# A change to a kernel

A Trainium2 kernel in raw Bass. Each change is traced through the code before it is run; then its result is given, and at the end why.

## The inputs

From the reference program:

~~~python
D_MODEL = 1024
BATCH = 1
SEQ = 512
DEPTH = 4
N_MIXERS = 3
EXPAND = 2
D_INNER = EXPAND * D_MODEL
POOL_WINDOWS = (2, 4, 8, 16)
N_POOL_GROUPS = len(POOL_WINDOWS)
POOL_GROUP = D_INNER // N_POOL_GROUPS
CONV_WIDTH = 3
N_HEADS = 16
QK_NOPE_DIM = 128
QK_ROPE_DIM = 64
V_HEAD_DIM = D_INNER // N_HEADS
Q_LORA_RANK = 384
KV_LORA_RANK = 256
MLA_IN_DIM = Q_LORA_RANK + KV_LORA_RANK + QK_ROPE_DIM + D_INNER
ATTN_SCALE = (QK_NOPE_DIM + QK_ROPE_DIM) ** -0.5
ROPE_BASE = 10000.0
Q_BLOCK = 128
NORM_EPS = 1e-6
MAX_POS_OFFSET = 1024
N_POOL = (DEPTH + 2) // 3
N_CONV = (DEPTH + 1) // 3
N_MLA = DEPTH // 3
DEPTH_2 = 2
CHUNK = 64
EPS = 1e-6
ROPE_THETA = 10000.0
SB_HEAD_DIM = 64
SB_WIDTH = D_MODEL // 2
SB_HEADS = SB_WIDTH // SB_HEAD_DIM
DF_HEAD_DIM = 64
DF_WIDTH = D_MODEL - SB_WIDTH
DF_HEADS = DF_WIDTH // (2 * DF_HEAD_DIM)
MIX_WIDTH = SB_WIDTH + DF_WIDTH
PROJ_WIDTH = 3 * SB_WIDTH + 3 * DF_WIDTH
D_FF = 4 * D_MODEL
_drawn_inputs = setup_inputs
def setup_inputs(seed=0):
    out = dict(first_inputs(seed))
    for name, value in second_inputs(seed + 1).items():
        if name != "x":
            out[name + "_2"] = value
    return out
def setup_inputs(seed=0):
    import zlib
    import numpy as np
    out = dict(_drawn_inputs(seed))
    spreads = {}
    factors = {'pool_scale': 3.173,
     'mla_norm': 8.0,
     'mla_q_norm': 8.0,
     'mla_kv_norm': 8.0,
     'attn_norm_2': 4.046,
     'subln_norm_2': 7.638,
     'lam_q2_2': 8.0,
     'mlp_norm_2': 3.677,
     'final_norm_2': 2.827}
    for name, (base, spread) in spreads.items():
        noise = np.random.default_rng([zlib.crc32(name.encode()), seed]).standard_normal(out[name].shape)
        drawn = base * np.exp(spread * noise) if base else spread * noise
        out[name] = __import__('jax').numpy.asarray(drawn.astype(out[name].dtype))
    for name, factor in factors.items():
        out[name] = (out[name] * factor).astype(out[name].dtype)
    return out
~~~

## The kernel

This version passes the check below. Parts that the changes do not touch are left out, as marked.

~~~python
import itertools
import math
from contextlib import ExitStack
import numpy as np
import concourse.bass as bass
from concourse import mybir
F32 = mybir.dt.float32
F32R = mybir.dt.float32r
I32 = mybir.dt.int32
ALU = mybir.AluOpType
ACT = mybir.ActivationFunctionType
AXX = mybir.AxisListType.X
S = 512
# ... lines 14 to 41 left out
KOFF = (0, 512, 896, 1152)
# ... lines 43 to 70 left out
        self.do = handle
        self.sems = sems
        self.past = {}
    def wait_ge(self, name, value):
        if value > self.past.get(name, 0):
            self.past[name] = value
            self.do.wait_ge(self.sems[name], value)
# ... lines 78 to 83 left out
    def mark(self, name, *results, by=1):
        self.total[name] += by
        for r in results:
            assert r not in self.value or r[0] in ("accfree", "wfree", "stored"), r
            self.value[r] = (name, self.total[name])
        return self.sems[name], by
    def at(self, *result):
        if self.known is None:
            return "act", 0
        return self.known[result]
def unit_table(D):
    units, index, lows = [], {}, False
    def add(key, src, ncol, dup=False):
# ... lines 97 to 99 left out
    def low(on):
        flips.append((len(units), on))
    def out_units(name, w, rb, first=0):
# ... lines 103 to 150 left out
        qk, v, wo = D[f"qk{l}"], D[f"v{l}"], D[f"wo{l}"]
# ... lines 152 to 172 left out
        for at, now in flips:
# ... lines 174 to 179 left out
    def add(key, i=None):
# ... lines 181 to 244 left out
def program(nc, D, out):
    ctx = ExitStack()
    with ctx:
# ... lines 248 to 252 left out
        YH = [sb(f"yh{i}", S, F32R) for i in range(8)]
        YL = [sb(f"yl{i}", S, F32R) for i in range(8)]
        G = [sb(f"g{i}", S, F32R) for i in range(20)]
# ... lines 256 to 273 left out
        small = sb("small", 64)
# ... lines 275 to 278 left out
        def f(ap):
            return ap.bitcast(F32)
# ... lines 281 to 288 left out
        def sc(base, i, n=1):
            return small[:, base + i:base + i + n]
# ... lines 291 to 296 left out
        def ps(*key):
            return PS[place.get(key, 0)]
        def dqk(h):
            return (((YH[4], YL[4]), (YH[5], YL[5])), ((YH[6], YL[6]), (YH[7], YL[7])),
# ... lines 301 to 307 stand in the diff
        qh, ql, kh, kl = G[12:16]
        RQ = G[16:18]
# ... lines 310 to 322 left out
        LAM, GS = small[:, 60:61], small[:, 61:62]
# ... lines 324 to 331 left out
        def pe_program(handle, c):
# ... lines 333 to 341 left out
            def bank(*key):
                i = ring[0].pop(0)
                ring[0].append(i)
                return use(i, key)
# ... lines 346 to 352 left out
            def gemm8(key, h, l, ready=None, norm=None):
                n = unit[key]
                wh, wl = unit_ready(n)
                b = bank(*key)
                for k in range(8):
# ... lines 358 to 361 left out
                    cc = slice(k * 128, k * 128 + 128)
                    mm = mm3(b[:, :], wh[:, cc], wl[:, cc], h[k][:, :], l[k][:, :], k == 0, k == 7)
                mm.then_inc(*mark("group", ("mm",) + key, ("wfree", n)))
            def xgemm(st, *key, first=False, norm=None):
                gemm8(key, XH, XL, (lambda k: ("xl", st, k)) if first else None, norm)
            def out_proj(name, rb, first=0):
                for m in range(first, 8):
                    gemm8((name, rb, m), YH, YL, (lambda k: ("yl", name, rb, k)) if m == first else None)
            def sum_squares(use):
                b = bank("rs", use)
                pe.wait_ge(*at(*last_square(use)))
                pe.wait_ge(*at("const"))
                pe.do.matmul(b[:, :], ones, ACC[:, :], start=True, stop=True).then_inc(
                    *mark("group", ("mm", "rs", use), ("accfree", use)))
            def row_squares(use, src=None):
                b = bank("rr", use)
# ... lines 378 to 380 left out
                mm.then_inc(*mark("group", ("mm", "rr", use), ("accfree", use)))
            def first_pair(st, keys, rows):
                ns = [unit[key] for key in keys]
                ws = [unit_ready(n) for n in ns]
                bs = [bank(*key) for key in keys]
# ... lines 386 to 391 left out
                for key, n, (wh, wl), b in zip(keys, ns, ws, bs):
# ... lines 393 to 396 left out
                    mm.then_inc(*mark("group", ("mm",) + key, ("wfree", n)))
            def pool_layer(j, st):
                for g in range(4):
# ... lines 400 to 407 left out
                    for i2 in range(2):
                        n = unit["grp", j, g, i2]
                        wh, wl = unit_ready(n)
                        for ii in range(2):
# ... lines 412 to 418 left out
                            mm.then_inc(*mark("group", ("mm", "grp", j, g, 2 * i2 + ii), ("wfree", n)))
# ... lines 420 to 432 left out
            def turn_probs(src, key):
                for kbs, k0, n in TP:
# ... lines 435 to 441 left out
                    mm.then_inc(*mark("group", ("mm", "tp") + key + (kbs[0],)))
            def weigh_v(key, col, PH, PL, VH, VL):
                b = bank("pv", *key)
                for kb in range(4):
                    cc = slice(KOFF[kb], KOFF[kb] + 512 - 128 * kb)
                    mm = mm3(b[:, kb * 128:512], VH(kb, col), VL(kb, col), PH[:, cc], PL[:, cc], kb == 0, kb == 3)
                mm.then_inc(*mark("group", ("mm", "pv") + key))
            def mla_layer():
                def q_up(key, n, cols):
# ... lines 451 to 455 left out
                    mm.then_inc(*mark("group", ("mm",) + key, ("wfree", n)))
                def k_up(h, n, c0):
# ... lines 458 to 462 left out
                    mm.then_inc(*mark("group", ("mm", "kn", h), ("wfree", n)))
# ... lines 464 to 470 left out
                def v_pair(h, halves=range(2)):
                    n = unit["vk", h]
                    wh, wl = unit_ready(n)
                    for half in halves:
# ... lines 475 to 481 left out
                        mm.then_inc(*mark("group", ("mm", "vv", h, half), ("wfree", n)))
# ... lines 483 to 492 left out
                def scores(h):
# ... lines 494 to 501 left out
                    rope(b01[:, 128:384], h, 1).then_inc(*mark("group", ("mm", "sc", h, 16)))
                    rope(b2[:, 0:384], h, 2).then_inc(*mark("group", ("mm", "sc", h, 32)))
                    rope(b3[:, :], h, 3).then_inc(*mark("group", ("mm", "sc", h, 34)))
                def pv(h):
                    pe.wait_ge(*at("ptl", "m", h, 2))
                    pe.wait_ge(*at("vl", h - h % 2, 1))
                    def part(t):
                        return lambda kb, col: t[:, kb * 256 + col:kb * 256 + col + 128]
                    weigh_v(("m", h), (h % 2) * 128, PTH, PTL, part(vh), part(vl))
                def out_part(m, ks):
# ... lines 512 to 518 left out
                    if ks[-1] == 7:
                        mm.then_inc(*mark("group", ("mm", "mo", 1, m), ("wfree", n)))
# ... lines 521 to 564 left out
                pv(14)
# ... lines 566 to 570 left out
                pv(15)
# ... lines 572 to 576 left out
            def second_layer(l):
                st = 4 + 2 * l
                def v_part(which, part, half):
                    n = unit["v", l, which, part, half]
                    wh, wl = unit_ready(n)
                    for tb in range(4):
                        key = ("v", l, which, part, tb // 2)
                        b = bank(*key) if half == 0 and tb % 2 == 0 else ps(*key)
                        o = b[:, (tb % 2) * 256:(tb % 2) * 256 + 256]
                        tc = slice(tb * 128, tb * 128 + 128)
                        for kk in range(4):
                            k = 4 * half + kk
                            if which == 0 and part == 0 and tb == 0:
                                pe.wait_ge(*at("xl", st, k))
                            cc = slice(kk * 256, kk * 256 + 256)
# ... lines 592 to 596 left out
                        if done:
                            mm.then_inc(*mark("group", *done))
                def norms():
# ... lines 600 to 602 left out
                    if l == 0:
                        b = bank("rs", "ob")
                        pe.wait_ge(*at("obsq", 7))
                        pe.do.matmul(b[:, :], ones, OB[:, :], start=True, stop=True).then_inc(
                            *mark("group", ("mm", "rs", "ob")))
# ... lines 608 to 611 left out
                def sb_scores(h):
                    p, e = h // 2, h % 2
                    q_h, q_l, k_h, k_l = sqk(p)
                    rr = slice(64 * e, 64 * e + 64)
# ... lines 616 to 618 left out
                    for n, (kbs, k0, width) in enumerate(GR):
                        b = use(sb_banks[n], ("ss", l, h, kbs[0]))
                        for kb in kbs:
                            o = b[:, KOFF[kb] - k0:KOFF[kb] - k0 + 512 - 128 * kb]
                            kc, qc = slice(kb * 128, kb * 128 + 128), slice(kb * 128, 512)
                            mm3(o, k_h[rr, kc], k_l[rr, kc], q_h[rr, qc], q_l[rr, qc], kb == kbs[0], False)
                    for kbs, k0, width in GR:
                        b = ps("ss", l, h, kbs[0])
                        for kb in kbs:
                            o = b[:, KOFF[kb] - k0:KOFF[kb] - k0 + 128]
                            mm = pe.do.matmul(o, identr[:, :], hidden[:, :], start=False, stop=kb == kbs[-1])
                        mm.then_inc(*mark("group", ("mm", "ss", l, h, kbs[0])))
                def sb_between(h):
                    for n, (kbs, k0, width) in enumerate(GR):
# ... lines 633 to 635 left out
                        for kb in reversed(kbs):
                            for jb in range(kb, 4):
                                lhs = trir if jb == kb else onesr
                                c0 = KOFF[kb] - k0
                                o = b[:, c0 + 128 * (jb - kb):c0 + 512 - 128 * kb]
                                cc = slice(KOFF[jb], KOFF[jb] + 512 - 128 * jb)
                                pe.do.matmul(o, lhs[:, :], SBH[:, cc], start=jb == kb, stop=False)
# ... lines 643 to 654 stand in the diff
                    pe.wait_ge(*at("t1split", l, "dk", h))
                    for qb in DF_QBS[base]:
                        qc, n = slice(qb * 128, qb * 128 + 128), 128 * (qb + 1)
                        c0 = 128 if qb == 1 else 0
                        b0, b1 = [ps("ds", l, h, 0, m) if qb == 1 else bank("ds", l, h, qb, m) for m in range(2)]
                        lo, hi = slice(0, 64), slice(64, 128)
# ... lines 661 to 666 left out
                    mm.then_inc(*mark("group", ("mm", "ds", l, h, base)))
# ... lines 668 to 670 left out
                def df_pv(h):
                    VH, VL = VS[1]
                    pe.wait_ge(*at("ptl", l, h, 2))
                    pe.wait_ge(*at("vsl", l, 1, h // 2, 3))
                    weigh_v((l, "d", h), slice(h * 128, h * 128 + 128), DFH, DFL,
                            lambda kb, col: VH[kb][:, col], lambda kb, col: VL[kb][:, col])
                def df_squares(h):
                    sum_squares(("df", l, h))
                def wo(half, m, parts=(0, 1, 2, 3)):
                    n = unit["wo", l, half, m // 2]
                    wh, wl = unit_ready(n)
                    b = bank("wo", l, half, m) if parts[0] == 0 else ps("wo", l, half, m)
                    for i in parts:
                        k = WO_ROWS[half][i]
                        pe.wait_ge(*at("yl", "wo", l, k))
                        cc = slice(i * 256 + (m % 2) * 128, i * 256 + (m % 2) * 128 + 128)
                        mm = mm3(b[:, :], wh[:, cc], wl[:, cc], YH[k][:, :], YL[k][:, :], i == 0, i == 3)
                    if parts[-1] == 3:
                        mm.then_inc(*mark("group", ("mm", "wo", l, half, m), ("wfree", n)))
# ... lines 690 to 707 left out
                sb_between(5), wo(0, 1), df_squares(2), sb_scores(6), wo(0, 4), df_turn(3), sb_pv(5), df_pv(3)
                wo(0, 5), wo(0, 3)
# ... lines 710 to 717 stand in the diff
                    for i in range(2 if qd == 0 else 0, 8):
                        xgemm(st + 1, "f1", l, qd, i, norm=st + 1 if qd == 0 and i == 3 else None)
# ... lines 720 to 725 left out
            def turn_x(tb, half):
                b = bank("ox", tb, half)
# ... lines 728 to 731 left out
                mm.then_inc(*mark("group", ("mm", "ox", tb, half)))
            def last_product():
                for half in range(2):
                    bs = [bank("ft", half, tb) for tb in range(4)]
                    for kp in range(4):
# ... lines 737 to 741 left out
                        for i, tb in steps:
# ... lines 743 to 745 left out
                            tc, cc = slice(tb * 128, tb * 128 + 128), slice(i * S, i * S + S)
                            mm = mm3(bs[tb][:, :], YH[k][:, tc], YL[k][:, tc], wh[:, cc], wl[:, cc], k == 0, k == 7)
                            if k == 7:
                                done = [("mm", "ft", half, tb)] + ([("wfree", n)] if tb == 3 else [])
                                mm.then_inc(*mark("group", *done))
                        if kp < 3:
                            mm.then_inc(*mark("group", ("wfree", n)))
# ... lines 753 to 771 left out
        def act_program(handle, c):
# ... lines 773 to 793 left out
            def high(dst, src, need, done, scale=None):
                act.wait_ge(*at(*need))
                if scale is None:
                    act.do.activation(dst, src, ACT.Copy).then_inc(*mark("act", done))
                else:
                    act.do.activation(dst, src, ACT.Copy, scale=scale).then_inc(*mark("act", done))
# ... lines 800 to 808 left out
            def root(use, n, log=False):
# ... lines 810 to 818 left out
                if log:
                    dst = own_temp(act, at, "rs", *use[1:])
                    act.wait_ge(*at("root", use))
                    act.do.activation(dst, t, ACT.Exp, scale=-0.5).then_inc(
                        *mark("act", ("rstd", use), ("tfree",) + rt_key(use)))
            def root_rows(use, col):
                b = ps("rr", use)
                act.wait_ge(*at("mm", "rr", use))
                act.do.activation(small[:, col + 4:col + 8], b[:, 0:4], ACT.Sqrt, bias=eps, scale=1.0 / 1024).then_inc(
# ... lines 828 to 879 left out
            def sines():
                for dst, nm in ((SIN, "sin"), (COS, "cos")):
                    act.wait_ge(*at("angle", nm))
                    act.do.activation(dst[:, :], dst[:, :], ACT.Sin).then_inc(*mark("act", (nm,)))
# ... lines 884 to 924 left out
            def mla_layer(done):
# ... lines 926 to 953 left out
                def turned(h):
                    turn_high(PTH, ("m", h), None, ("mm", "pv", "m", h - 1) if h else None)
# ... lines 956 to 960 left out
                def v_high(h):
                    for half in range(2):
                        if h:
                            act.wait_ge(*at("mm", "pv", "m", h - 1))
# ... lines 965 to 1003 left out
                for h in range(1, 15):
                    turned(h - 1)
# ... lines 1006 to 1033 left out
                turned(14)
# ... lines 1035 to 1038 left out
                turned(15)
# ... lines 1040 to 1044 left out
            def between(m):
# ... lines 1046 to 1055 left out
                high(XH[m][:, :], x[m][:, :], ("xf", m), ("xh", 4, m), vcol("attn_norm0", m))
            def second_layer(l, done):
                st = 4 + 2 * l
# ... lines 1059 to 1067 stand in the diff
                        root_rows(st, 0)
                    else:
                        root(4, 1024)
                        root_rows(4, 0)
                def both_norms():
                    if l == 0:
# ... lines 1074 to 1077 left out
                        act.do.activation(small[:, 4:8], small[:, 4:8], ACT.Sqrt, bias=eps, scale=1.0 / 1024).then_inc(
                            *mark("act", ("boths", 1)))
                    act.do.preload_act_table_set("natural_log_exp_and_others")
                def plain(nm, p):
                    dst = sqk(p)[0 if nm == "sq" else 2]
                    if p > 1:
                        act.wait_ge(*at("mm", "ss", l, 2 * p - 3 if p == 2 else 5, 0))
                    high(dst[:, :], temp("pj", l, nm, p), ("pj", l, nm, p), ("plh", l, nm, p))
                def turned(nm, h):
                    swap(l, nm, h, ps(nm, l, h), ("mm", nm, l, h))
                def rot(nm, h):
                    if h == 2:
                        act.wait_ge(*at("mm", "ss", l, 3, 0) if nm == "dq" else at("mm", "ds", l, 0, 16))
                    if h == 3:
                        act.wait_ge(*at("mm", "ds", l, 1, 16))
                    high(dqk(h)[0 if nm == "dq" else 1][0][:, :], temp("t1", l, nm, h), ("t1", l, nm, h),
# ... lines 1094 to 1109 left out
                def keep(h):
                    if h:
                        act.wait_ge(*at("mm", "pv", l, "s", h - 1))
                    for kbs, k0, n in GR:
                        high(SBH[:, k0:k0 + n], SA[:, k0:k0 + n], ("kept", l, h, kbs[0]), ("kph", l, h, kbs[0]))
                def weights_of(h):
                    act.wait_ge(*at("mm", "sb", l, h, 0))
                    for kbs, k0, n in GR:
                        act.wait_ge(*at("logw", l, h, kbs[0]))
# ... lines 1119 to 1130 stand in the diff
                        act.wait_ge(*at("mm", "tp", l, h - 1, 2))
                    blocks = []
                    for qb in qbs:
                        for m in range(2):
                            n = 128 * (qb + 1)
                            src = ps("ds", l, h, 0 if qb == 1 else qb, m)
                            c0 = 128 if qb == 1 else 0
                            blocks.append((src[:, c0:c0 + n], (GA, GB)[m][:, OFF[qb]:OFF[qb] + n]))
                    free = [("psfree", "ds", l, h, qb, m) for qb in qbs if qb != 1 for m in range(2)]
                    exps(blocks, base, 0.125, ("neg", l, h, base)).then_inc(*mark("act", ("exp", l, h, base), *free))
                def df_turn(h):
                    turn_high(DFH, (l, h), None, ("mm", "pv", l, "d", h - 1) if h else None)
                def df_out(h):
                    if h:
                        act.wait_ge(*at("yl", "wo", l, 4 + h - 1))
                    else:
                        act.wait_ge(*at("mm", "rr", "ob") if l == 0 else at("yl", "wo", 0, 7))
                    act.wait_ge(*at("mm", "pv", l, "d", h))
                    act.do.activation(OB[:, :], ps("pv", l, "d", h)[:, :], ACT.Copy).then_inc(
                        *mark("act", ("oc", l, h), ("psfree", "pv", l, "d", h)))
                    square(("df", l, h), 0, OB[:, :], ("oc", l, h))
                def df_root(h):
                    root(("df", l, h), 128, True)
                def df_high(h):
                    if h in (1, 2):
                        act.wait_ge(*at("mm", "ds", l, h + 1, 16))
                    high(YH[4 + h][:, :], OB[:, :], ("on", l, h), ("yh", "wo", l, 4 + h))
                act.wait_ge(*at("lamsum", l))
                act.do.activation(small[:, 58:60], small[:, 56:58], ACT.Exp).then_inc(*mark("act", ("lamexp", l)))
# ... lines 1160 to 1171 left out
                keep(0)
                taking('v', l, 0, 1, 1)
                turned("dq", 0)
# ... lines 1175 to 1177 left out
                turned("dk", 0)
# ... lines 1179 to 1181 left out
                taking('dk', l, 1)
                plain("sq", 1)
# ... lines 1184 to 1191 stand in the diff
                weights_of(1)
                df_exp(0, 32)
                rot("dk", 1)
                df_exp(0, 16)
                turned("dk", 2)
                taking('dq', l, 1)
                turned("dq", 1)
# ... lines 1199 to 1201 left out
                df_turn(0)
                rot("dq", 1)
# ... lines 1204 to 1212 stand in the diff
                weights_of(2)
                df_out(0)
                soft(3)
                df_exp(1, 32)
                df_exp(1, 16)
                taking('dq', l, 3)
# ... lines 1219 to 1226 stand in the diff
                taking('sq', l, 2)
                plain("sk", 2)
# ... lines 1229 to 1234 left out
                df_out(1)
                soft(4)
                df_exp(2, 32)
                df_exp(2, 16)
# ... lines 1239 to 1244 stand in the diff
                rot("dk", 3)
                taking('sk', l, 3)
                df_high(1)
                weights_of(4)
                df_out(2)
                df_exp(3, 34)
                plain("sq", 3)
# ... lines 1252 to 1260 stand in the diff
                taking('wo', l, 0, 1)
                df_turn(3)
# ... lines 1263 to 1270 stand in the diff
                df_root(3)
# ... lines 1272 to 1280 stand in the diff
                x_high(st + 1, 0)
                taking('wo', l, 1, 2)
# ... lines 1283 to 1334 left out
        def dve_program(handle, c):
# ... lines 1336 to 1361 left out
            def low(dst, src, h, need, *done):
                dve.wait_ge(*at(*need))
                dve.do.tensor_tensor(dst, src, f(h), ALU.subtract).then_inc(*mark("dve", *done))
            def low_scaled(dst, src, h, scale, need, *done):
                dve.wait_ge(*at(*need))
                dve.do.scalar_tensor_tensor(dst, src, scale, f(h), ALU.mult, ALU.subtract).then_inc(*mark("dve", *done))
            def recip_root(use, dst):
                dve.wait_ge(*at("root", use))
                dve.do.reciprocal(dst, temp(*rt_key(use))).then_inc(
                    *mark("dve", ("rstd", use), ("tfree",) + rt_key(use)))
            def recip_rows(use, *done):
                dve.wait_ge(*at("rootr", use))
                dve.do.reciprocal(small[:, 0:4], small[:, 4:8]).then_inc(*mark("dve", *done))
            def scaled(dst, st, key, *done):
                dve.wait_ge(*at("mm", *key))
                dve.wait_ge(*at("rstd", st))
                dve.do.tensor_tensor(dst, ps(*key)[:, :], R[:, :], ALU.mult).then_inc(
# ... lines 1379 to 1406 left out
            def pool_layer(j, st, out_st):
                sc_name = f"pool_scale{j}"
                for g in range(4):
                    w = 2 ** (g + 1)
                    for i in range(4):
# ... lines 1412 to 1421 left out
                        for d in range(g + 1):
                            dst = (names[d % 2],) + key
# ... lines 1424 to 1471 left out
                        dve.do.tensor_tensor(CD, ps("cc", i)[:, :], CR2, ALU.mult).then_inc(
                            *mark("dve", ("psfree", "cc", i)))
# ... lines 1474 to 1549 left out
            def mla_layer():
# ... lines 1551 to 1594 left out
                def pv(h):
                    t = own_temp(dve, at, "py", h)
                    dve.wait_ge(*at("mm", "pv", "m", h))
                    dve.wait_ge(*at("mzs", h))
                    dve.do.tensor_tensor(t, ps("pv", "m", h)[:, :], Z3[h % 3], ALU.mult).then_inc(
# ... lines 1600 to 1647 left out
                for h in range(1, 15):
# ... lines 1649 to 1652 left out
                    if h % 2:
# ... lines 1654 to 1664 left out
                        pv(h - 1)
                        y_low(h - 1)
                    else:
# ... lines 1668 to 1672 left out
                        pv(h - 1)
# ... lines 1674 to 1685 left out
                pv(14)
                y_low(14)
                turn_low(PTL, PTH, ("m", 15))
                pv(15)
# ... lines 1690 to 1696 left out
            def second_layer(l):
                st = 4 + 2 * l
                def scalars():
# ... lines 1700 to 1705 left out
                    dve.do.tensor_reduce(small[:, 56:58], s, AXX, ALU.add).then_inc(
                        *mark("dve", ("lamsum", l), ("tfree", "lam", l)))
                    dve.wait_ge(*at("lamexp", l))
                    dve.do.scalar_tensor_tensor(LAM, small[:, 59:60], linit(l), small[:, 58:59], ALU.subtract,
# ... lines 1710 to 1712 left out
                def norms():
# ... lines 1714 to 1720 left out
                    for n, o, r, key in ((0, t, R1, ("rs", "ob")), (1, small[:, 4:8], small[:, 0:4], ("rr", "ob"))):
# ... lines 1722 to 1727 left out
                def both_norms():
# ... lines 1729 to 1731 left out
                    for n, o, r, dst, done in (
                            (0, t, R1, R[:, :], (("rstdr",), ("tfree", "both"))),
                            (1, small[:, 4:8], small[:, 0:4], small[:, 0:4], (("rows", 0),))):
# ... lines 1735 to 1737 left out
                        dve.do.tensor_tensor(dst, o, r, ALU.mult).then_inc(*mark("dve", *done))
                def turn_by_norm():
                    dve.wait_ge(*at("rstdr")) if l == 0 else dve.wait_ge(*at("rstd", st))
                    dve.wait_ge(*at("cos2", l))
                    dve.do.tensor_tensor(COS[:, :], COS[:, :], R[:, :], ALU.mult).then_inc(*mark("dve", ("cosr", l)))
# ... lines 1743 to 1751 stand in the diff
                    t = own_temp(dve, at, "pj", l, nm, k)
                    dve.wait_ge(*at("rstdr")) if l == 0 else dve.wait_ge(*at("rstd", st))
# ... lines 1754 to 1759 left out
                def plain(nm, k):
                    o = 0 if nm == "sq" else 2
                    low(sqk(k)[o + 1][:, :], temp("pj", l, nm, k), sqk(k)[o][:, :],
                        ("plh", l, nm, k), ("pl", l, nm, k), ("tfree", "pj", l, nm, k))
                def turned(nm, h):
                    turn_cos((l, nm, h), ps(nm, l, h)[:, :], (("cosr", l), ("mm", nm, l, h), ("sw", l, nm, h)),
                             ("psfree", nm, l, h))
                def rot(nm, h):
                    dh, dl = dqk(h)[0 if nm == "dq" else 1]
                    low(dl[:, :], temp("t1", l, nm, h), dh[:, :], ("t1h", l, nm, h), ("t1split", l, nm, h),
# ... lines 1770 to 1780 left out
                def keep(h):
                    for kbs, k0, n in GR:
                        low(SBL[:, k0:k0 + n], SA[:, k0:k0 + n], SBH[:, k0:k0 + n], ("kph", l, h, kbs[0]),
                            ("kpl", l, h, kbs[0]))
# ... lines 1785 to 1789 left out
                            *mark("dve", ("logw", l, h, kbs[0]), ("psfree", "sb", l, h, kbs[0])))
                def weights_of(h):
# ... lines 1792 to 1801 stand in the diff
                    for qb in DF_QBS[base]:
                        for m in range(2):
                            c0 = 128 if qb == 1 else 0
                            blocks.append(ps("ds", l, h, 0 if qb == 1 else qb, m)[:, c0:c0 + 128 * (qb + 1)])
                    if h:
                        dve.wait_ge(*at("exp", l, h - 1, base))
                    maxima(blocks, [("mm", "ds", l, h, base)] * len(blocks), m_chunk, 0.125, base, (l, h, base))
                def df_sums(h):
                    for base, qbs in DF_SETS:
                        n = 2 * len(qbs)
                        s1, rc = small[:, base + 9:base + 8 + n:2], small[:, base + 13:base + 12 + n:2]
                        dve.wait_ge(*at("exp", l, h, base))
                        dve.do.reciprocal(rc, s1).then_inc(*mark("dve", ("rec", l, h, base)))
                    for base, qbs in DF_SETS:
                        n = 2 * len(qbs)
                        s0, rc = small[:, base + 8:base + 7 + n:2], small[:, base + 13:base + 12 + n:2]
# ... lines 1818 to 1821 left out
                    for base, qbs in DF_SETS:
                        n = 2 * len(qbs)
                        s0 = small[:, base + 8:base + 7 + n:2]
                        dve.do.scalar_tensor_tensor(sc(48 + 4 * (h % 2), qbs[0], len(qbs)), s0, 128.0 * EPS, s0, ALU.mult,
                                                    ALU.mult).then_inc(*mark("dve", ("eps", l, h, base)))
                def df_join(h):
                    for base, qbs in DF_SETS:
                        dve.wait_ge(*at("recl", l, h, base))
                        for i, qb in enumerate(qbs):
                            o = slice(OFF[qb], OFF[qb] + 128 * (qb + 1))
# ... lines 1832 to 1848 left out
                def df_low(h):
                    low(YL[4 + h][:, :], OB[:, :], YH[4 + h][:, :], ("yh", "wo", l, 4 + h), ("yl", "wo", l, 4 + h))
# ... lines 1851 to 1864 left out
                keep(0)
                turned("dq", 0)
# ... lines 1867 to 1869 left out
                turned("dk", 0)
                weights_of(0)
                rot("dk", 0)
                project("sq", 1)
                plain("sq", 1)
# ... lines 1875 to 1883 stand in the diff
                plain("sk", 1)
                weights_of(1)
                df_sums(0)
                df_join(0)
                turned("dk", 2)
                rot("dk", 1)
                turned("dq", 1)
                soft(2)
                df_turn(0)
                rot("dq", 1)
# ... lines 1894 to 1901 stand in the diff
                df_max(1, 32)
                df_eps(0)
                df_max(1, 16)
                soft(3)
                df_sums(1)
                df_join(1)
# ... lines 1908 to 1915 stand in the diff
                plain("sk", 2)
                project("sq", 2)
                df_turn(1)
                df_max(2, 34)
# ... lines 1920 to 1923 left out
                df_max(2, 32)
                df_max(2, 16)
                df_eps(1)
                soft(4)
                df_sums(2)
# ... lines 1929 to 1934 stand in the diff
                rot("dk", 3)
                between(4)
                sb_out(3)
                df_low(1)
                df_max(3, 34)
                weights_of(4)
                df_max(3, 32)
                wo_add(2)
                df_eps(2)
# ... lines 1944 to 1952 stand in the diff
                df_sums(3)
# ... lines 1954 to 1956 left out
                df_turn(3)
                wo_add(4)
# ... lines 1959 to 1964 stand in the diff
                weights_of(6)
                df_eps(3)
                wo_add(5)
                wo_add(3)
                wo_add(6)
# ... lines 1970 to 1980 stand in the diff
                add_out(4, ("wo", l, 1, 4), ("x", st + 1, 4))
# ... lines 1982 to 1994 left out
                def ff_low(qd, i):
                    low(YL[i][:, :], temp("ff", l, qd, i), YH[i][:, :], ("yh", f"f2{l}", qd, i),
# ... lines 1997 to 2048 left out
        def pool_program(handle, c):
# ... lines 2050 to 2174 left out
            def second_layer(l):
# ... lines 2176 to 2181 left out
                def turned(nm, h):
                    turn((l, nm, h))
# ... lines 2184 to 2265 left out
        def sp_program(handle, c):
# ... lines 2267 to 2288 left out
            for l in range(2):
# ... lines 2290 to 2293 left out
                turned = [("m", 14)] if l == 0 else [(0, nm, h) for nm in ("dq", "dk") for h in range(4)]
# ... lines 2295 to 2441 left out
~~~

## The check

Each version is built for the chip and then run in the instruction-level simulator with its race detector on. The run must end, and the outputs must be finite and agree with the reference within bounds. A version can fail by a data race, a semaphore race, a deadlock, NaN or inf, wrong values, a read of memory that it has not written, or a refusal by the build. The simulator fills memory that was never written with NaN and refuses most reads of bytes that still belong to an earlier tile.

## Change 1, to the kernel above

~~~diff
--- before.py
+++ after.py
@@ -301,7 +301,10 @@
                     ((YH[3], YL[3]), (YH[5], YL[5])), ((YH[6], YL[6]), (YH[7], YL[7])))[h]
         def sqk(p):
             return (YH[2], YL[2], YH[3], YL[3]) if p == 1 else G[8:12]
-        VS = ((G[0:4], G[4:8]), (G[12:16], G[16:20]))
+        VS = (G[0:8], (G[12:16], G[16:20]))
+        def v_halves(kb, part):
+            v = VS[0][2 * kb + part][:, :].rearrange("p (h s c) -> p h s c", h=4, s=2)
+            return v[:, :, 0, :], v[:, :, 1, :]
         SA, SL, SBH, SBL = SETS[0]
         GA, GB, DFH, DFL = SETS[1]
         QH, QLO, KVH, KVL, KRH, KRL = G[0:3], G[3:6], G[6:8], G[8:10], G[10], G[11]
@@ -643,12 +646,15 @@
                                 mm = pe.do.matmul(o, lhs[:, :], SBL[:, cc], start=False, stop=jb == 3)
                         mm.then_inc(*mark("group", ("mm", "sb", l, h, kbs[0])))
                 def sb_pv(h):
-                    p = h // 2
-                    VH, VL = VS[0]
                     pe.wait_ge(*at("bpl", l, h, 0))
-                    pe.wait_ge(*at("vsl", l, 0, p // 2, 3))
-                    weigh_v((l, "s", h), slice(p * 128, p * 128 + 128), SBH, SBL,
-                            lambda kb, col: VH[kb][:, col], lambda kb, col: VL[kb][:, col])
+                    pe.wait_ge(*at("vsl", l, 0, h // 4, 3))
+                    b = bank("pv", l, "s", h)
+                    for kb in range(4):
+                        cc = slice(KOFF[kb], KOFF[kb] + 512 - 128 * kb)
+                        v = VS[0][2 * kb + h // 4][:, h % 4 * 128:h % 4 * 128 + 128]
+                        pe.do.matmul(b[:, kb * 128:512], v, SBH[:, cc], start=kb == 0, stop=False)
+                        mm = pe.do.matmul(b[:, kb * 128:512], v, SBL[:, cc], start=False, stop=kb == 3)
+                    mm.then_inc(*mark("group", ("mm", "pv", l, "s", h)))
                 def df_scores(h, base):
                     (q_h, q_l), (k_h, k_l) = dqk(h)
                     pe.wait_ge(*at("t1split", l, "dq", h))
@@ -710,8 +716,8 @@
                 sb_between(6), wo(0, 6), sb_scores(7), sb_pv(6), df_squares(3), wo(1, 2, (0, 1))
                 wo(1, 1, (0, 1)), wo(0, 7), wo(1, 0, (0, 1))
                 sb_between(7), wo(1, 1, (2,)), wo(1, 4, (0, 1, 2)), wo(1, 3, (0, 1, 2)), sb_pv(7)
-                wo(1, 0, (2,)), wo(1, 2, (2,)), wo(1, 1, (3,)), wo(1, 0, (3,)), wo(1, 4, (3,)), wo(1, 2, (3,))
-                wo(1, 3, (3,)), wo(1, 5), wo(1, 7), wo(1, 6)
+                wo(1, 0, (2,)), wo(1, 2, (2,)), wo(1, 5, (0, 1, 2)), wo(1, 1, (3,)), wo(1, 0, (3,)), wo(1, 4, (3,))
+                wo(1, 2, (3,)), wo(1, 3, (3,)), wo(1, 5, (3,)), wo(1, 7), wo(1, 6)
                 first_pair(st + 1, [("f1", l, 0, 0), ("f1", l, 0, 1)], LAST_ROWS)
                 ring[0] = [home[i] for i in LAST_BANKS]
                 for qd in range(4):
@@ -1059,9 +1065,12 @@
                 def v_high(which, part):
                     for tb in range(4):
                         act.wait_ge(*at("rows", l))
-                        high(VS[which][0][tb][:, part * 256:part * 256 + 256],
-                             ps("v", l, which, part, tb // 2)[:, (tb % 2) * 256:(tb % 2) * 256 + 256],
-                             ("mm", "v", l, which, part, tb // 2), ("vsh", l, which, part, tb), small[:, tb:tb + 1])
+                        dst = VS[1][0][tb][:, part * 256:part * 256 + 256]
+                        src = ps("v", l, which, part, tb // 2)[:, (tb % 2) * 256:(tb % 2) * 256 + 256]
+                        if which == 0:
+                            dst, src = v_halves(tb, part)[0], src.rearrange("p (h c) -> p h c", h=4)
+                        high(dst, src, ("mm", "v", l, which, part, tb // 2), ("vsh", l, which, part, tb),
+                             small[:, tb:tb + 1])
                 def norms():
                     if l:
                         root(st, 1024)
@@ -1119,12 +1128,16 @@
                         act.do.activation(SA[:, k0:k0 + n], SA[:, k0:k0 + n], ACT.Exp).then_inc(
                             *mark("act", ("wexp", l, h, kbs[0])))
                         high(SBH[:, k0:k0 + n], SA[:, k0:k0 + n], ("wexp", l, h, kbs[0]), ("bph", l, h, kbs[0]))
+                def sb_tail(h):
+                    p, e = h // 2, h % 2
+                    if p == 3:
+                        act.wait_ge(*at("mm", "ds", l, 2, 16))
+                    high(YL[p][64 * e:64 * e + 64, :], ps("pv", l, "s", h)[64:128, :], ("mm", "pv", l, "s", h),
+                         ("pvtail", l, h))
                 def sb_out(h):
                     p, e = h // 2, h % 2
                     rr = slice(64 * e, 64 * e + 64)
-                    if p == 3:
-                        act.wait_ge(*at("mm", "ds", l, 2, 16))
-                    high(YH[p][rr, :], ps("pv", l, "s", h)[rr, :], ("mm", "pv", l, "s", h), ("yh", "wo", l, p, e))
+                    high(YH[p][rr, :], ps("pv", l, "s", h)[0:64, :], ("pvsum", l, h), ("yh", "wo", l, p, e))
                 def df_exp(h, base):
                     qbs = DF_QBS[base]
                     if h:
@@ -1184,8 +1197,9 @@
                 soft(1)
                 df_exp(0, 34)
                 keep(1)
+                sb_tail(0)
+                turned("dk", 1)
                 sb_out(0)
-                turned("dk", 1)
                 taking('sk', l, 1)
                 taking('dk', l, 2)
                 plain("sk", 1)
@@ -1204,9 +1218,10 @@
                 rot("dk", 2)
                 v_high(1, 1)
                 keep(2)
-                sb_out(1)
+                sb_tail(1)
                 taking('v', l, 1, 0, 0)
                 taking('v', l, 1, 0, 1)
+                sb_out(1)
                 df_exp(1, 34)
                 v_high(1, 0)
                 taking('dq', l, 2)
@@ -1219,8 +1234,9 @@
                 turned("dq", 2)
                 df_root(0)
                 turned("dq", 3)
+                sb_tail(2)
+                keep(3)
                 sb_out(2)
-                keep(3)
                 rot("dq", 2)
                 taking('sk', l, 2)
                 df_high(0)
@@ -1239,6 +1255,7 @@
                 turned("dk", 3)
                 df_root(1)
                 keep(4)
+                sb_tail(3)
                 taking('sq', l, 3)
                 df_turn(2)
                 sb_out(3)
@@ -1252,9 +1269,10 @@
                 soft(5)
                 df_exp(3, 32)
                 keep(5)
-                sb_out(4)
+                sb_tail(4)
                 taking('wo', l, 0, 0)
                 plain("sk", 3)
+                sb_out(4)
                 df_exp(3, 16)
                 weights_of(5)
                 df_root(2)
@@ -1263,8 +1281,9 @@
                 soft(6)
                 df_high(2)
                 keep(6)
+                sb_tail(5)
+                df_out(3)
                 sb_out(5)
-                df_out(3)
                 taking('wo', l, 0, 3)
                 taking('wo', l, 0, 2)
                 weights_of(6)
@@ -1272,9 +1291,11 @@
                 soft(7)
                 df_high(3)
                 keep(7)
+                sb_tail(6)
                 taking('wo', l, 1, 0)
                 sb_out(6)
                 weights_of(7)
+                sb_tail(7)
                 sb_out(7)
                 taking('wo', l, 1, 1)
                 x_high(st + 1, 1)
@@ -1743,9 +1764,12 @@
                 def v_low(which, part):
                     for tb in range(4):
                         cc = slice(part * 256, part * 256 + 256)
-                        low_scaled(VS[which][1][tb][:, cc],
-                                   ps("v", l, which, part, tb // 2)[:, (tb % 2) * 256:(tb % 2) * 256 + 256],
-                                   VS[which][0][tb][:, cc], small[:, tb:tb + 1], ("vsh", l, which, part, tb | 1),
+                        h, dst = [v[tb][:, cc] for v in VS[1]]
+                        src = ps("v", l, which, part, tb // 2)[:, (tb % 2) * 256:(tb % 2) * 256 + 256]
+                        if which == 0:
+                            h, dst = v_halves(tb, part)
+                            src = src.rearrange("p (h c) -> p h c", h=4)
+                        low_scaled(dst, src, h, small[:, tb:tb + 1], ("vsh", l, which, part, tb | 1),
                                    ("vsl", l, which, part, tb),
                                    *([("psfree", "v", l, which, part, tb // 2)] if tb % 2 else []))
                 def project(nm, k):
@@ -1792,10 +1816,16 @@
                     for kbs, k0, n in GR:
                         low(SBL[:, k0:k0 + n], SA[:, k0:k0 + n], SBH[:, k0:k0 + n], ("bph", l, h, kbs[0]),
                             ("bpl", l, h, kbs[0]))
+                def sb_sum(h):
+                    p, e = h // 2, h % 2
+                    b = ps("pv", l, "s", h)
+                    dve.wait_ge(*at("pvtail", l, h))
+                    dve.do.tensor_tensor(b[0:64, :], b[0:64, :], f(YL[p][64 * e:64 * e + 64, :]), ALU.add).then_inc(
+                        *mark("dve", ("pvsum", l, h)))
                 def sb_out(h):
                     p, e = h // 2, h % 2
                     rr = slice(64 * e, 64 * e + 64)
-                    low(YL[p][rr, :], ps("pv", l, "s", h)[rr, :], YH[p][rr, :], ("yh", "wo", l, p, e),
+                    low(YL[p][rr, :], ps("pv", l, "s", h)[0:64, :], YH[p][rr, :], ("yh", "wo", l, p, e),
                         ("yl", "wo", l, p) if e else ("ylx", l, p), ("psfree", "pv", l, "s", h))
                 def df_max(h, base):
                     blocks = []
@@ -1875,9 +1905,10 @@
                 df_max(0, 34)
                 soft(1)
                 keep(1)
-                sb_out(0)
+                sb_sum(0)
                 turned("dk", 1)
                 project("sk", 1)
+                sb_out(0)
                 between(1)
                 df_max(0, 32)
                 df_max(0, 16)
@@ -1894,8 +1925,9 @@
                 rot("dk", 2)
                 v_low(1, 1)
                 keep(2)
+                sb_sum(1)
+                df_max(1, 34)
                 sb_out(1)
-                df_max(1, 34)
                 between(2)
                 v_low(1, 0)
                 weights_of(2)
@@ -1908,8 +1940,9 @@
                 turned("dq", 2)
                 df_norm(0)
                 turned("dq", 3)
+                sb_sum(2)
+                keep(3)
                 sb_out(2)
-                keep(3)
                 rot("dq", 2)
                 project("sk", 2)
                 df_low(0)
@@ -1929,6 +1962,7 @@
                 df_join(2)
                 turned("dk", 3)
                 keep(4)
+                sb_sum(3)
                 project("sq", 3)
                 df_turn(2)
                 df_norm(1)
@@ -1944,9 +1978,10 @@
                 soft(5)
                 keep(5)
                 wo_add(0)
-                sb_out(4)
+                sb_sum(4)
                 project("sk", 3)
                 df_max(3, 16)
+                sb_out(4)
                 between(5)
                 plain("sq", 3)
                 plain("sk", 3)
@@ -1959,6 +1994,7 @@
                 df_norm(2)
                 soft(6)
                 keep(6)
+                sb_sum(5)
                 df_low(2)
                 between(6)
                 sb_out(5)
@@ -1970,11 +2006,13 @@
                 df_norm(3)
                 soft(7)
                 keep(7)
+                sb_sum(6)
                 df_low(3)
                 between(7)
                 sb_out(6)
                 weights_of(7)
                 wo_add(7)
+                sb_sum(7)
                 sb_out(7)
                 add_out(1, ("wo", l, 1, 1), ("x", st + 1, 1))
                 add_out(0, ("wo", l, 1, 0), ("x", st + 1, 0))
~~~

### Trace

1. The hunks in order.
 - `VS[0]` becomes `G[0:8]`; `v_halves` views a 512-column tile as 4 heads × 2 halves × 64.
 - `sb_pv` uses a 128-wide stationary [high 64 | low 64], with two matmuls per `kb`, into `bank("pv", l, "s", h)`.
 - PE tail: `wo(1, 5, (0, 1, 2))` moves ahead of the five `(3,)` parts.
 - ACT and DVE `v_high`/`v_low` get 3-D operands for `which == 0`.
 - ACT gains `sb_tail` (PSUM 64:128 to `YL[p]`, mark `pvtail`); `sb_out` waits `pvsum` and reads PSUM 0:64.
 - DVE gains `sb_sum` (mark `pvsum`); its `sb_out` reads 0:64.
 - Call lists: tails and sums are inserted; `sb_out` moves later for several heads.

2. Layout of V. Is each head's pair where `sb_pv` reads it? `v_halves(kb, part)` takes `VS[0][2 * kb + part]`, 512 columns as h=4, s=2, c=64. Head j's high half is at columns 128j..128j+63 and its low half at 128j+64..128j+127. `sb_pv` reads `VS[0][2 * kb + h // 4][:, h % 4 * 128:h % 4 * 128 + 128]`. Head 0 reads G0, G2, G4, G6 at 0:128; head 5 reads G1, G3, G5, G7 at 128:256; head 7 reads the same four at 384:512. The source is 256 columns split into 4×64. Every index matches.

3. Arithmetic. Rows 0:64 accumulate Vh·(Ph+Pl), and rows 64:128 accumulate Vl·(Ph+Pl). For `kb` 0 the output is 0:512 with `start=True`; for `kb` 3 it is 384:512, and the last matmul has `stop=True`. The first `start` covers all 128 partitions and 512 columns, so the later matmuls add. Adding the halves gives the full product. The tail is rounded into an F32R `YL`, but it is already the small correction term.

4. Readiness of V. `pe.wait_ge(*at("vsl", l, 0, h // 4, 3))` equals the old `p // 2`. DVE marks `vsl` at `tb` 3 after the earlier blocks, and each `low_scaled` waits `("vsh", l, which, part, tb | 1)`, so the high half precedes it. Both halves of all four tiles are written before the read.

5. Does ACT now overwrite G4 or G6 too early, where DVE wrote before? `high` waits the `v` matmul, behind PE's earlier reads of Q and KV or of the previous layer's V. It also waits `("rows", l)`, which covers earlier DVE work on layer 0's norm path. Remaining users of G4..G7 are in omitted lines; the printed ones are ordered.

6. Operand legality. `sb_tail` is an ACT copy from PSUM partitions 64:128 to SBUF at 64e. `sb_sum` has one PSUM input, `b[0:64, :]`, and one SBUF input at partition 0 or 64, writing fp32 to PSUM. The Trainium skill's PSUM page allows a VectorE instruction one PSUM tensor input and 4-byte writes. Its VectorE page puts the quadrant hazard on two SBUF inputs; here there is one. In `sb_out` the `low` call likewise has one PSUM and one SBUF input. The 3-D operands keep partitions in dim 0. Legal.

7. Ordering inside one head. The chain is: PE `mm` → ACT `pvtail` → DVE `pvsum` → ACT `yh` → DVE `yl` and `psfree`. ACT and DVE touch the bank strictly in turn. `YL[p]` is written by ACT, read by `sb_sum`, then overwritten by `low` after `yh`, itself after `pvsum`. Another head's half of the same `YL[p]` uses the other 64 partitions. No race closes here.

8. Earlier contents of `YL[p]`. `sqk(1)` holds YH[2], YL[2], YH[3], YL[3]; `sb_tail(4)` writes YL[2] only after pv 4, behind scores 2 and 3 on PE. `dqk(2)` uses YL[3]; `sb_tail` repeats `if p == 3: act.wait_ge(*at("mm", "ds", l, 2, 16))` before writing. Older contents of YL[0] and YL[1] were PE operands of preceding layers, which PE finished before pv 0. Safe.

9. Do the reordered queues deadlock between ACT and DVE?
 - Head 0: ACT tail, turned, out; DVE sum, turned, project, out. The sum needs only the tail; closed.
 - Head 2: ACT tail, `keep(3)`, out; DVE sum, `keep(3)`, out. `keep(3)` on DVE needs `kph`, which ACT issues without waiting for `pvsum`.
 - Head 4: ACT `plain("sk", 3)` sits between tail and out and needs DVE `project("sk", 3)`, which follows `sb_sum(4)` alone. Its other wait is scores 5.
 - Head 5: ACT `df_out(3)` waits `("yl", "wo", l, 6)` from `df_low(2)`, after `sb_sum(5)`; that sum needs only the earlier tail. `df_high(2)` was already issued before `keep(6)`.
 - Heads 6 and 7: sum precedes `sb_out` on DVE, tail precedes `sb_out` on ACT. No cycle.

10. Is a PSUM bank held too long? `psfree` of pv 0 now comes after `project("sk", 1)`, of pv 1 after `df_max(1, 34)`, and of pv 4 after `project("sk", 3)` and `df_max(3, 16)`. A cycle needs PE to want that same bank before those products. The bank order of those stretches is in lines left out, so this stays open. For heads 3, 5, 6 and 7 no new PE-dependent DVE work was placed before the release.

11. `wo(1, 5, (0, 1, 2))`. Its `bank` call is still the first after pv 7, because the `(2,)` and `(3,)` parts use `ps`; every ring slot stays as it was. It shares weight unit 2 with `m` = 4, already waited for, and `wfree` still ends with `m` = 5. Could its bank be one still open? Open groups are `m` = 0, 1, 2, 3, 4, plus pv 7: six of the eight banks. If its ring slot named one of the five open `wo` banks, PE would wait on a release behind its own later `(3,)` part. The ring contents are left out. Two banks outside those six exist, so a sound slot is possible but not proved. Its parts 0 to 2 need the same rows that the `m` = 4 parts 0 to 2 already needed.

12. Other users of `VS[0]`: the printed `df_pv` reads `VS[1]` only, and both V writers branch on `which`. The new marks `pvtail` and `pvsum` are unique per `l, h`, so `mark`'s assertion holds.

13. Weighing. No printed line gives wrong values, an unordered access or an illegal operand. The riskiest new access is the tail written into `YL[p]`; the `ds` wait for p = 3 and PE order for the rest close it. What remains is a possible bank deadlock through the longer-held pv banks or the hoisted `wo(1, 5)`, which the omitted ring would decide. The forecast is a pass, with deadlock as the main alternative.

Verdict before the run: it passes the check (chance of passing: 71 in 100).

### Result

The version passed the check. It also gave the right result on a Trainium2 chip.

## Why change 1 passed

A near version was refused by the build:

~~~text
AssertionError: tensor_tensor: in0 and in1 cannot both be in PSUM; an instruction reads at most one non-scalar input from PSUM (copy one to SBUF first)
  line 2354, in _: dve_program(e, counts)
  line 2067, in dve_program: second_layer(0)
  line 1894, in second_layer: sb_sum(0)
  line 1810, in sb_sum: dve.do.tensor_tensor(b[0:64, :], b[0:64, :], b[64:128, :], ALU.add).then_inc(
~~~

From that version to this one (the hunks that bear on the fault; 14 others are left out):

~~~diff
--- before.py
+++ after.py
@@ -1129,9 +1129,13 @@
                             *mark("act", ("wexp", l, h, kbs[0])))
                         high(SBH[:, k0:k0 + n], SA[:, k0:k0 + n], ("wexp", l, h, kbs[0]), ("bph", l, h, kbs[0]))
+                def sb_tail(h):
+                    p, e = h // 2, h % 2
+                    if p == 3:
+                        act.wait_ge(*at("mm", "ds", l, 2, 16))
+                    high(YL[p][64 * e:64 * e + 64, :], ps("pv", l, "s", h)[64:128, :], ("mm", "pv", l, "s", h),
+                         ("pvtail", l, h))
                 def sb_out(h):
                     p, e = h // 2, h % 2
                     rr = slice(64 * e, 64 * e + 64)
-                    if p == 3:
-                        act.wait_ge(*at("mm", "ds", l, 2, 16))
                     high(YH[p][rr, :], ps("pv", l, "s", h)[0:64, :], ("pvsum", l, h), ("yh", "wo", l, p, e))
                 def df_exp(h, base):
@@ -1806,7 +1818,8 @@
                             ("bpl", l, h, kbs[0]))
                 def sb_sum(h):
+                    p, e = h // 2, h % 2
                     b = ps("pv", l, "s", h)
-                    dve.wait_ge(*at("mm", "pv", l, "s", h))
-                    dve.do.tensor_tensor(b[0:64, :], b[0:64, :], b[64:128, :], ALU.add).then_inc(
+                    dve.wait_ge(*at("pvtail", l, h))
+                    dve.do.tensor_tensor(b[0:64, :], b[0:64, :], f(YL[p][64 * e:64 * e + 64, :]), ALU.add).then_inc(
                         *mark("dve", ("pvsum", l, h)))
                 def sb_out(h):
~~~

The easiest place to break was the join of the two halves that the 128-wide stationary leaves in PSUM rows 0:64 and 64:128. VectorE may take only one tensor input from PSUM. The near version's `sb_sum` read `b[0:64, :]` and `b[64:128, :]` together, and the build refused that line: "in0 and in1 cannot both be in PSUM". The Trainium skill's PSUM page has the same limit, and says trn2 reads the second such input as zeros with no error.

Here ACT's `sb_tail` first copies rows 64:128 into `YL[p][64 * e:64 * e + 64, :]` and marks `pvtail`. DVE waits `at("pvtail", l, h)` and adds that SBUF operand to `b[0:64, :]`, leaving one PSUM input. ACT's `sb_out` waits `pvsum`, and DVE's `low` waits `yh` before it overwrites the tail in `YL[p]`. For p = 3, `act.wait_ge(*at("mm", "ds", l, 2, 16))` moved into `sb_tail`, now the first writer of the row that `dqk(2)` used.

The refusal came at the first `sb_sum(0)`, so the near version's call order was not run.

The trace in hindsight. The forecast was right. Step 6 decided it: one PSUM and one SBUF input in `sb_sum`; steps 7 and 8 close the borrowed `YL[p]`.

Step 10 is false in "For heads 3, 5, 6 and 7 no new PE-dependent DVE work was placed before the release": each of the four gains `sb_sum(h)`, which waits `pvtail`, itself behind PE's `("mm", "pv", l, "s", h)`.

Steps 10 and 11 rested on the left-out bank ring. The pass settles both doubts for this version: neither the longer-held pv banks nor the hoisted `wo(1, 5, (0, 1, 2))` deadlocks in the simulator, and the chip run also ended with the right result. Step 5 also left other users of G4 to G7 to omitted lines.

To carry over. When a matmul is repacked so that partial results sit in two PSUM partition ranges, check that the VectorE instruction joining them takes only one tensor input from PSUM, then trace who used the SBUF staging rows before and who overwrites them after.
